# A change to a kernel

A Trainium2 kernel in Tile for eight cores. Each change is traced through the code before it is run; then its result is given, and at the end why.

## The inputs

From the reference program:

~~~python
D_MODEL = 1024
BATCH = 1
SEQ = 2048
DEPTH = 1
HEAD_DIM = 64
ATTN_WIDTH = 3 * D_MODEL // 4
N_ATTN_HEADS = ATTN_WIDTH // HEAD_DIM
CONV_WIDTH = D_MODEL - ATTN_WIDTH
MIX_WIDTH = ATTN_WIDTH + CONV_WIDTH
IN_WIDTH = 4 * ATTN_WIDTH + 4 * CONV_WIDTH
CONV_K = 3
DILATED_PATTERNS = ((128, 1), (512, 4), (2048, 16))
BLOCK = 128
ROPE_THETA = 10000.0
NORM_EPS = 1e-6
kernel_name = "hybrid_dilated_attn_shortconv_layer"
_drawn_inputs = setup_float32
def setup_float32(seed: int = 0) -> dict:
    key = jax.random.key(0)
    ks = jax.random.split(key, 6)
    x = jax.random.normal(ks[0], (BATCH, SEQ, D_MODEL), jnp.float32)
    norm_pre_g = 1.0 + 0.01 * jax.random.normal(ks[1], (D_MODEL,), jnp.float32)
    w_in = jax.random.normal(ks[2], (D_MODEL, IN_WIDTH), jnp.float32) * D_MODEL ** -0.5
    conv_w = jax.random.normal(ks[3], (CONV_K, CONV_WIDTH), jnp.float32) * CONV_K ** -0.5
    w_out = jax.random.normal(ks[4], (MIX_WIDTH, D_MODEL), jnp.float32) * MIX_WIDTH ** -0.5
    norm_post_g = 1.0 + 0.01 * jax.random.normal(ks[5], (D_MODEL,), jnp.float32)
    return {"x": x, "norm_pre_g": norm_pre_g, "w_in": w_in, "conv_w": conv_w,
            "w_out": w_out, "norm_post_g": norm_post_g}
def setup_float32(seed=0):
    import zlib
    import numpy as np
    out = dict(_drawn_inputs(seed))
    spreads = {}
    factors = {'norm_pre_g': 3.561, 'norm_post_g': 7.66}
    for name, (base, spread) in spreads.items():
        noise = np.random.default_rng([zlib.crc32(name.encode()), seed]).standard_normal(out[name].shape)
        drawn = base * np.exp(spread * noise) if base else spread * noise
        out[name] = __import__('jax').numpy.asarray(drawn.astype(out[name].dtype))
    for name, factor in factors.items():
        out[name] = (out[name] * factor).astype(out[name].dtype)
    return out
def setup_inputs():
    return {k: jnp.asarray(v).astype(jnp.bfloat16) for k, v in setup_float32(0).items()}
~~~

## The kernel

This version passes the check below. Parts that the changes do not touch are left out, as marked.

~~~python
import numpy as np
import ml_dtypes
from concourse import mybir
import concourse.bass as bass
BF = mybir.dt.bfloat16
F32 = mybir.dt.float32
ACTF = mybir.ActivationFunctionType
ALU = mybir.AluOpType
NPBF = ml_dtypes.bfloat16
SHIFT = 24.0
LO, HI = float(NPBF(np.exp(-70.0))), float(NPBF(np.exp(70.0)))
def input_shard_spec():
    return {}
def _consts():
    pos = np.arange(2048, dtype=np.float64)
    inv = 10000.0 ** (-np.arange(32, dtype=np.float64) * 2.0 / 64)
    ang = inv[:, None] * pos[None, :]
    cos = np.tile(np.cos(ang), (4, 1))
    s = np.sin(ang)
    sin = np.concatenate([-s, s, -s, s], 0)
    cs = np.stack([cos, sin], 1).astype(NPBF)
    perm = np.zeros((128, 128))
# ... lines 23 to 27 left out
    def masks(q1, q4):
        on = (q4[None] - k) % 4 == 0
        return [k <= q1[None], (k <= q4[None]) * (1 + on), k >= q1[None], (k >= q4[None]) * 1 + on, on]
# ... lines 31 to 47 left out
    hm[0, 0:2] = 0.0
    return cs, sq, maskb, sel.astype(NPBF), pair, hm
def _exact_consts():
    ang = np.arange(2048, dtype=np.float64)[:, None] * (10000.0 ** (-np.arange(32, dtype=np.float64) * 2.0 / 64))[None]
    c, s = np.cos(ang), np.sin(ang)
    rp = np.concatenate([c, c, -s, s], 1).astype(np.float32)
    qi = np.arange(128)[:, None]
    kj = np.arange(256)[None]
    ok = (qi + 128 - kj >= 0) & (qi + 128 - kj <= 128)
    mk = np.stack([ok, ok & (kj >= 128)], 0)
    return rp, np.where(mk, 0.0, -1e30).astype(np.float32), np.eye(128).astype(NPBF)
def exact_path(tc, ins, out):
# ... lines 60 to 62 left out
    qkv = nc.dram_tensor("e_qkv", [2048, 2304], BF)
    gz = nc.dram_tensor("e_gz", [2048, 1280], F32)
    uz = nc.dram_tensor("e_uz", [2050, 256], F32)
    num = nc.dram_tensor("e_num", [3, 2048, 768], F32)
    md = nc.dram_tensor("e_md", [3, 2048, 24], F32)
    with tc.sbuf_pool(name="ec", bufs=1) as ec:
        idn = ec.tile([128, 128], BF, name="e_idn")
        nc.sync.dma_start(out=idn[:], in_=id_d[:, :])
        g8 = ec.tile([128, 1024], BF, name="e_g")
        nc.sync.dma_start(out=g8[:], in_=ins["norm_pre_g"].rearrange("(o d) -> o d", o=1).broadcast_to([128, 1024]))
        gp = ec.tile([128, 1024], BF, name="e_gp")
        nc.sync.dma_start(out=gp[:], in_=ins["norm_post_g"].rearrange("(o d) -> o d", o=1).broadcast_to([128, 1024]))
        cw = ec.tile([128, 3, 256], BF, name="e_cw")
        for j in range(3):
            nc.sync.dma_start(out=cw[:, j, :], in_=ins["conv_w"][j:j + 1, :].broadcast_to([128, 256]))
        mh = ec.tile([128, 1], F32, name="e_mh")
        nc.vector.memset(mh[:], -0.5)
        zr = ec.tile([2, 256], F32, name="e_zr")
        nc.vector.memset(zr[:], 0.0)
        nc.sync.dma_start(out=uz[0:2, :], in_=zr[:])
        def rms(wkp, xt):
            sq = wkp.tile([128, 1024], F32, name="e_sq")
            ss = wkp.tile([128, 1], F32, name="e_ss")
            nc.scalar.activation(sq[:], xt, ACTF.Square, accum_out=ss[:])
            nc.vector.tensor_scalar(ss[:], ss[:], 1.0 / 1024, 1e-6, op0=ALU.mult, op1=ALU.add)
            nc.gpsimd.tensor_tensor(ss[:], ss[:], mh[:], op=ALU.pow)
            return ss
        def silu(wkp, z, n, name):
            th = wkp.tile([128, n], F32, name=name)
            nc.scalar.activation(th[:], z, ACTF.Tanh, scale=0.5)
            nc.vector.tensor_scalar(th[:], th[:], 0.5, 0.5, op0=ALU.mult, op1=ALU.add)
            nc.vector.tensor_tensor(th[:], th[:], z, op=ALU.mult)
            return th
        with tc.sbuf_pool(name="e1", bufs=1) as e1, tc.psum_pool(name="ep1", bufs=2) as ep:
            wi = e1.tile([128, 8, 4096], BF, name="e_wi")
            nc.sync.dma_start(out=wi[:], in_=ins["w_in"].rearrange("(k p) e -> p k e", p=128))
            with tc.For_i(0, 16, 1) as i:
                r0 = i * 128
                xt = e1.tile([128, 1024], BF, name="e_x")
                nc.sync.dma_start(out=xt[:], in_=x[bass.ds(r0, 128), :])
                rp = e1.tile([128, 4, 32], F32, name="e_rp")
                nc.sync.dma_start(out=rp[:], in_=rp_d[bass.ds(r0, 128), :].rearrange("p (a f) -> p a f", a=4))
                rs = rms(e1, xt[:])
                h = e1.tile([128, 1024], BF, name="e_h")
                nc.vector.scalar_tensor_tensor(h[:], xt[:], rs[:], g8[:], op0=ALU.mult, op1=ALU.mult)
                hT = e1.tile([128, 8, 128], BF, name="e_hT")
                for k in range(8):
                    tp = ep.tile([128, 128], BF, name="e_tp")
                    nc.tensor.transpose(tp[:], h[:, 128 * k:128 * k + 128], idn[:])
                    nc.vector.tensor_copy(hT[:, k, :], tp[:])
                z = e1.tile([128, 4096], F32, name="e_z")
                for e in range(8):
                    ps = ep.tile([128, 512], F32, name="e_ps")
# ... lines 116 to 118 left out
                ro = e1.tile([128, 2304], BF, name="e_ro")
                zv = z[:, 0:1536].rearrange("p (h a f) -> p h a f", a=2, f=32)
                t1 = e1.tile([128, 24, 2, 32], F32, name="e_t1")
                t2 = e1.tile([128, 24, 2, 32], F32, name="e_t2")
# ... lines 123 to 128 left out
                go = e1.tile([128, 1280], F32, name="e_go")
# ... lines 130 to 133 left out
                u = e1.tile([128, 256], F32, name="e_u")
                nc.vector.tensor_tensor(u[:], z[:, 3072:3328], z[:, 3584:3840], op=ALU.mult)
                nc.sync.dma_start(out=uz[bass.ds(r0 + 2, 128), :], in_=u[:])
        for pi, d in enumerate((1, 4, 16)):
            with tc.sbuf_pool(name=f"e2_{d}", bufs=1) as e2, tc.psum_pool(name=f"ep2_{d}", bufs=2) as ep:
                nb = 16 // d
                with tc.For_i(0, 16, 1) as u:
# ... lines 141 to 143 left out
                    def rows(t, s, c0, c1):
                        return t[bass.ds(s, 128, d), c0:c1]
                    mk = e2.tile([128, 256], F32, name="e_mk")
# ... lines 147 to 149 left out
                    qc = e2.tile([128, 2304], BF, name="e_qc")
                    nc.sync.dma_start(out=qc[:], in_=rows(qkv, cur, 0, 2304))
                    kp = e2.tile([128, 1536], BF, name="e_kp")
                    nc.sync.dma_start(out=kp[:], in_=rows(qkv, prv, 768, 2304))
                    nm = e2.tile([128, 768], F32, name="e_nm")
                    mo = e2.tile([128, 24], F32, name="e_mo")
                    for h2 in range(6):
                        tp = ep.tile([128, 3, 128], BF, name="e_tq")
                        for j, src in enumerate((qc[:, 128 * h2:128 * h2 + 128], kp[:, 128 * h2:128 * h2 + 128], qc[:, 768 + 128 * h2:896 + 128 * h2])):
                            nc.tensor.transpose(tp[:, j, :], src, idn[:])
                        qk = e2.tile([128, 3, 128], BF, name="e_qk")
                        nc.vector.tensor_copy(qk[:], tp[:])
                        for hh in range(2):
                            hd = 2 * h2 + hh
                            pr = slice(64 * hh, 64 * hh + 64)
                            sp_ = ep.tile([128, 256], F32, name="e_sp")
                            nc.tensor.matmul(sp_[:], qk[pr, 0, :], qk[pr, 1:3, :].rearrange("p a k -> p (a k)"), start=True, stop=True)
                            s = e2.tile([128, 256], F32, name="e_s")
                            nc.vector.scalar_tensor_tensor(s[:], sp_[:], 0.125, mk[:], op0=ALU.mult, op1=ALU.add)
                            nc.vector.reduce_max(mo[:, hd:hd + 1], s[:], axis=mybir.AxisListType.X)
                            ng = e2.tile([128, 1], F32, name="e_ng")
                            nc.vector.tensor_scalar(ng[:], mo[:, hd:hd + 1], -1.0, None, op0=ALU.mult)
                            p = e2.tile([128, 256], BF, name="e_p")
                            nc.scalar.activation(p[:], s[:], ACTF.Exp, bias=ng[:], accum_out=mo[:, 12 + hd:13 + hd])
                            pt = ep.tile([128, 2, 128], BF, name="e_pt")
                            for j in range(2):
                                nc.tensor.transpose(pt[:, j, :], p[:, 128 * j:128 * j + 128], idn[:])
                            pT = e2.tile([128, 2, 128], BF, name="e_pT")
                            nc.vector.tensor_copy(pT[:], pt[:])
                            op_ = ep.tile([128, 64], F32, name="e_op")
# ... lines 180 to 184 left out
        with tc.sbuf_pool(name="e3", bufs=1) as e3, tc.psum_pool(name="ep3", bufs=2) as ep:
            wo = e3.tile([128, 8, 1024], BF, name="e_wo")
            nc.sync.dma_start(out=wo[:], in_=ins["w_out"].rearrange("(k p) d -> p k d", p=128))
            with tc.For_i(0, 16, 1) as i:
                r0 = i * 128
                nm = e3.tile([128, 3, 768], F32, name="e_nm3")
                mo = e3.tile([128, 3, 24], F32, name="e_mo3")
# ... lines 192 to 194 left out
                go = e3.tile([128, 1280], F32, name="e_go3")
                nc.sync.dma_start(out=go[:], in_=gz[bass.ds(r0, 128), :])
                us = e3.tile([128, 3, 256], F32, name="e_us")
                for j in range(3):
                    nc.sync.dma_start(out=us[:, j, :], in_=uz[bass.ds(r0 + j, 128), :])
                xt = e3.tile([128, 1024], BF, name="e_x3")
                nc.sync.dma_start(out=xt[:], in_=x[bass.ds(r0, 128), :])
                mx = e3.tile([128, 12], F32, name="e_mx")
                nc.vector.tensor_tensor(mx[:], mo[:, 0, 0:12], mo[:, 1, 0:12], op=ALU.max)
                nc.vector.tensor_tensor(mx[:], mx[:], mo[:, 2, 0:12], op=ALU.max)
                w = e3.tile([128, 3, 12], F32, name="e_w")
                D = e3.tile([128, 12], F32, name="e_D")
                t = e3.tile([128, 12], F32, name="e_t")
# ... lines 208 to 216 left out
                o = e3.tile([128, 12, 64], F32, name="e_o")
# ... lines 218 to 225 left out
                mix = e3.tile([128, 1024], BF, name="e_mix")
# ... lines 227 to 232 left out
                mT = e3.tile([128, 8, 128], BF, name="e_mT")
                for k in range(8):
                    tp = ep.tile([128, 128], BF, name="e_tp3")
                    nc.tensor.transpose(tp[:], mix[:, 128 * k:128 * k + 128], idn[:])
                    nc.vector.tensor_copy(mT[:, k, :], tp[:])
                y = e3.tile([128, 1024], F32, name="e_y")
                for hf in range(2):
                    ps = ep.tile([128, 512], F32, name="e_ps3")
# ... lines 241 to 245 left out
                ot = e3.tile([128, 1024], BF, name="e_ot")
                nc.vector.tensor_tensor(ot[:], y[:], xt[:], op=ALU.add)
                nc.sync.dma_start(out=out[bass.ds(r0, 128), :], in_=ot[:])
def kernel(tc, ins, outs):
    nc = tc.nc
    out = outs[0][0]
    with tc.sbuf_pool(name="fl", bufs=1) as fl:
        bsum = fl.tile([1, 1], F32, name="bsum")
        bint = fl.tile([1, 1], mybir.dt.int32, name="bint")
        main_path(tc, ins, out, bsum, bint)
        bad = nc.values_load(bint[:], min_val=0, max_val=1)
        with tc.If(bad != 0):
            exact_path(tc, ins, out)
def main_path(tc, ins, out, bsum, bint):
# ... lines 260 to 265 left out
    pid = nc.sync.partition_id()
    pidg = nc.gpsimd.partition_id()
    pidv = nc.vector.partition_id()
    parv = (pidv % 2) * 32
# ... lines 270 to 277 left out
    ):
        xo = sb.tile([128, 2, 1024], BF, name="xo")
# ... lines 280 to 283 left out
        xh = sb.tile([8, 1024], BF, name="xh")
        hm = sb.tile([8, 1], F32, name="hm")
        cs = sb.tile([128, 2, 2048], BF, name="cs")
        sq = sb.tile([128, 2, 128], BF, name="sq")
# ... lines 288 to 290 left out
        g8 = sb.tile([14, 128], BF, name="g8")
        nc.sync.dma_start(out=g8[0:8, :], in_=ins["norm_pre_g"].rearrange("(k p) -> k p", k=8))
        nc.sync.dma_start(out=g8[8:14, :], in_=conv_w.rearrange("j (a p) -> (j a) p", p=128))
        wgc = sb.tile([128, 8, 1792], BF, name="wgc")
# ... lines 295 to 297 left out
        wqkv = sb.tile([128, 3, 8, 128], BF, name="wqkv")
        offa = nc.s_assert_within(pid * 128 - ((pid + 2) // 8) * 192, 0, 704, skip_runtime_bounds_check_because="pid is in range(8)")
        offb = (pid // 2) * 128 + 64
        def load_qkv(m):
            for o_ in (offa, offb):
                c_ = 0 if o_ is offa else 64
                nc.sync.dma_start(out=wqkv[:, m, :, c_:c_ + 64],
                                  in_=w_in[:, bass.ds(o_ + 768 * m, 64)].rearrange("(k p) e -> p k e", p=128))
        load_qkv(1)
# ... lines 307 to 309 left out
        wu = sb.tile([128, 512], BF, name="wu")
        nc.vector.memset(wu[:], 0.0)
        mh = sb.tile([128, 1], F32, name="mh")
        nc.vector.memset(mh[:], -0.5)
        nsh = sb.tile([128, 1], F32, name="nsh")
        nc.vector.memset(nsh[:], -SHIFT)
        one8 = sb.tile([8, 1], F32, name="one8")
        nc.vector.memset(one8[:], 1.0)
        V1 = sb.tile([128, 16, 192], BF, name="V1")
        V4 = sb.tile([128, 16, 192], BF, name="V4")
        nc.gpsimd.memset(V1[:, :, 64:128], 1.0)
        ho = sb.tile([128, 2, 1024], BF, name="ho")
        tl = sb.tile([1, 1], F32, name="tl")
        nc.scalar.activation(tl[:], mh[0:1, :], ACTF.Exp)
        for i in range(10):
            wps = pst.tile([128, 1024], F32, name="s")[:, 0:512]
            nc.tensor.matmul(wps[:], wu[:, 0:128], wu[:], start=True, stop=True)
        ssq = [sb.tile([128, 1], F32, name=f"ss{a}") for a in range(2)]
        rr = [sb.tile([128, 1], F32, name=f"rr{a}") for a in range(2)]
        for a in range(2):
            nc.scalar.activation(ho[:, a, :], xo[:, a, :], ACTF.Square, accum_out=ssq[a][:])
            nc.vector.tensor_scalar(rr[a][:], ssq[a][:], 1.0 / 1024, 1e-6, op0=ALU.mult, op1=ALU.add)
            nc.gpsimd.tensor_tensor(rr[a][:], rr[a][:], mh[:], op=ALU.pow)
            nc.vector.tensor_scalar(ho[:, a, :], xo[:, a, :], rr[a][:], None, op0=ALU.mult)
        gps = pst.tile([128, 14], BF, name="s")
        nc.tensor.transpose(gps[:], g8[:], ident[0:14, 0:14])
        gT = sb.tile([128, 8], F32, name="gT")
        nc.vector.tensor_copy(gT[:], gps[:, 0:8])
        cwT = sb.tile([128, 6], F32, name="cwT")
        nc.vector.tensor_scalar(cwT[:], gps[:, 8:14], 0.5, None, op0=ALU.mult)
        hT = sb.tile([128, 8, 4, 66], BF, name="hT")
        for a in range(2):
            for k4 in range(2):
                tp = pst.tile([128, 4, 128], BF, name="s") if a else pm.tile([128, 4, 128], BF, name="mm")
# ... lines 344 to 354 left out
        ev = [sb.tile([128, 8, 512], BF, name=f"ev{t}") for t in range(4)]
        rc = [None] + [sb.tile([128, 8, 64], BF, name=f"rc{t}") for t in range(1, 4)]
        rq = [sb.tile([128, 8, 32], BF, name=f"rq{u}") for u in range(2)]
        dn = [None] + [sb.tile([8, 96], BF, name=f"dn{t}") for t in range(1, 4)]
        dq = [sb.tile([8, 64 - 32 * u], BF, name=f"dq{u}") for u in range(2)]
        bad8 = sb.tile([1, 8, 5], BF, name="bad8")
        badc = sb.tile([8, 5], F32, name="badc")
        with tc.collective(replica_groups=[list(range(8))],
                           shared_outs=[e[:] for e in ev + rc[1:] + dn[1:] + rq + dq + [bad8]], sems=15) as cc:
            gate_p = sb.tile([1, 4], BF, name="gate_p")
            gate_t = sb.tile([1, 32], BF, name="gate_t")
            mb = sb.tile([128, 960], BF, name="mb")
            sel = sb.tile([8, 14, 128], BF, name="sel")
            pair = sb.tile([128, 2, 128], F32, name="pair")
            wo = sb.tile([128, 8, 1024], BF, name="wo")
            gp = sb.tile([128, 512], BF, name="gp")
            xr = sb.tile([128, 3, 512], BF, name="xr")
            gq = sb.tile([128, 256], BF, name="gq")
            xq = sb.tile([128, 2, 256], BF, name="xq")
            mq = sb.tile([128, 2, 192], BF, name="mq")
            def gather(t):
                n = cc.remote_dma_broadcast_einops(ev[t][:], hT[:, :, t, 2:66], remote_sem=cc.sems[t],
                                                   repeat="R p k f -> S p k (R f)")
                cc.wait_inc(cc.sems[t], n, acquire=[ev[t][:]])
            def load_rope(eng, h):
                eng.dma_start(out=cs[:, :, 512 * h:512 * h + 512], in_=cs_d[:, :, 512 * h:512 * h + 512])
            def load_w(eng, a, b):
                eng.dma_start(out=wgc[:, :, a:b], in_=wgc_src[:, :, a:b])
            def load_wo(a):
                nc.sync.dma_start(out=wo[:, a:a + 4, :], in_=w_out.rearrange("(k p) d -> p k d", p=128)[:, a:a + 4, :])
            def load_out():
                nc.sync.dma_start(out=pair[:], in_=pair_d[:, :, :])
                for h in range(2):
                    nc.sync.dma_start(out=gp[64 * h:64 * h + 64, :], in_=ins["norm_post_g"][512 * h:512 * h + 512].rearrange("(o d) -> o d", o=1).broadcast_to([64, 512]))
                    nc.sync.dma_start(out=xr[64 * h:64 * h + 64, :, :],
                                      in_=x[512:2048, :].rearrange("(t n) d -> n t d", t=3)[bass.ds(pid * 64, 64), :, 512 * h:512 * h + 512])
            def load_last():
                nc.sync.dma_start(out=mq[:], in_=mb_d.rearrange("u p f -> p u f")[:, :, 0:192])
                for h in range(4):
                    nc.sync.dma_start(out=gq[32 * h:32 * h + 32, :], in_=ins["norm_post_g"][256 * h:256 * h + 256].rearrange("(o d) -> o d", o=1).broadcast_to([32, 256]))
                    nc.sync.dma_start(out=xq[32 * h:32 * h + 32, :, :],
                                      in_=x[bass.ds(pid * 64, 64), 256 * h:256 * h + 256].rearrange("(u i) d -> i u d", u=2))
            ssh = sb.tile([8, 1], F32, name="ssh")
            hh = sb.tile([8, 1024], BF, name="hh")
            rh = sb.tile([8, 1], F32, name="rh")
            def halo():
                nc.scalar.activation(hh[:], xh[:], ACTF.Square, accum_out=ssh[:])
                nc.vector.tensor_scalar(rh[:], ssh[:], 1.0 / 1024, 1e-6, op0=ALU.mult, op1=ALU.add)
                nc.gpsimd.tensor_tensor(rh[:], rh[:], mh[0:8, :], op=ALU.pow)
                nc.vector.tensor_scalar(hh[:], xh[:], rh[:], hm[:], op0=ALU.mult, op1=ALU.mult)
            def halo_t():
                tph = pst.tile([128, 8, 8], BF, name="s")
                for k in range(8):
                    nc.tensor.transpose(tph[:, k, :], hh[:, 128 * k:128 * k + 128], ident[0:8, 0:8])
                nc.vector.tensor_tensor(hT[:, :, :, 0:2], tph[:].rearrange("p k (t i) -> p k t i", t=4),
                                        gT[:].unsqueeze(2).unsqueeze(3).to_broadcast([128, 8, 4, 2]), op=ALU.mult)
            sg = sb.tile([128, 6, 256], BF, name="sg")
            hTo = hT[:, :, :, 2:66]
            def silu2(dst, ps):
                th = w1.tile([128, 256], F32, name="th")
                nc.scalar.activation(th[:], ps, ACTF.Tanh, scale=0.5)
                nc.vector.scalar_tensor_tensor(dst, th[:], 1.0, ps, op0=ALU.add, op1=ALU.mult)
            def gate(i):
                ps = pst.tile([128, 1024], F32, name="s")[:, 0:512]
                for k in range(8):
                    nc.tensor.matmul(ps[:, 0:256], wgc[:, k, 128 * i:128 * i + 128], hTo[:, k], start=(k == 0), stop=(k == 7))
                silu2(sg[:, i, :], ps[:, 0:256])
            cv = sb.tile([128, 2, 256], BF, name="cv")
            def conv(a):
                def proj(c, halo):
                    ps = pm.tile([128, 512], F32, name="mm")
                    n = 264 if halo else 256
                    for k in range(8):
                        nc.tensor.matmul(ps[:, 0:n], wgc[:, k, 768 + 256 * c + 128 * a:768 + 256 * c + 128 * a + 128],
                                         hT[:, k] if halo else hTo[:, k], start=(k == 0), stop=(k == 7))
                    return ps[:, 0:n]
                ch = proj(0, True)
                chs = w1.tile([128, 264], F32, name="chs")
# ... lines 433 to 435 left out
                u = w1.tile([128, 4, 66], F32, name="u")
                nc.vector.tensor_tensor(u[:].rearrange("p t i -> p (t i)"), chs[:], c_c, op=ALU.mult)
                y = w1.tile([128, 4, 64], F32, name="y")
# ... lines 439 to 443 left out
                y2 = w1.tile([128, 256], F32, name="y2")
# ... lines 445 to 447 left out
                sgc = w1.tile([128, 256], F32, name="sgc")
# ... lines 449 to 451 left out
            K = sb.tile([128, 2048], BF, name="K")
            Qs = [sb.tile([128, 512], BF, name=f"Q{t}") for t in range(4)]
            def proj_pieces(t):
                def pr(m):
                    ps = pm.tile([128, 512], F32, name="mm")
                    for k in range(8):
                        nc.tensor.matmul(ps[:], wqkv[:, m, k, :], ev[t][:, k, :], start=(k == 0), stop=(k == 7))
                    z = wk.tile([128, 512], BF, name="z")
                    nc.scalar.activation(z[:], ps[:], ACTF.Copy)
                    t1 = wk.tile([128, 512], BF, name="t1")
                    nc.vector.tensor_tensor(t1[:], z[:], cs[:, 0, 512 * t:512 * t + 512], op=ALU.mult)
                    return z, t1
                def rot(z, t1):
                    pr_ = pst.tile([128, 1024], F32, name="s")[:, 0:512] if t < 3 else pm.tile([128, 512], F32, name="mm")
                    nc.tensor.matmul(pr_[:], perm, z[:], start=True, stop=True)
                    t2 = wk.tile([128, 512], BF, name="t2")
                    nc.vector.tensor_tensor(t2[:], pr_[:], cs[:, 1, 512 * t:512 * t + 512], op=ALU.mult)
                    return t1, t2
                zk = pr(1)
                yield
                pv = pst.tile([128, 1024], F32, name="s")[:, 0:512] if t < 3 else pm.tile([128, 512], F32, name="mm")
                def vv(j):
                    for k in range(8):
                        nc.tensor.matmul(pv[:, 128 * j:128 * j + 128], ev[t][:, k, 128 * j:128 * j + 128], wqkv[:, 2, k, :],
                                         start=(k == 0), stop=(k == 7))
                vv(0)
# ... lines 478 to 493 left out
                Q = Qs[t]
# ... lines 495 to 507 left out
            def pads(s_, n):
                for _ in range(n):
                    nc.tensor.matmul(s_[:, 0:512], wu[:, 0:128], wu[:], start=True, stop=True)
            def attn_pieces(t):
                Q = Qs[t]
                oA = po.tile([128, 512], F32, name="oA")
                oB = po.tile([128, 256], F32, name="oB")
                first = [True, True]
                QA, QB, KA, KB = Q[0:64, :], Q[64:128, :], K[0:64, :], K[64:128, :]
                def scores(blocks, nA, m, aoff, moff):
                    n, nB = len(blocks), nA // 2
                    s_ = pst.tile([128, 1024], F32, name="s")
# ... lines 520 to 523 left out
                    p = pp.tile([128, 768], BF, name="p")
# ... lines 525 to 530 left out
                def pvs(p, blocks, nA, m):
                    nB = nA // 2
                    for i, (ks, vt, qa, qb) in enumerate(blocks):
                        nc.tensor.matmul(oA[:, qa], vt[0:m, 0:128], p[0:m, nA * i:nA * i + nA], start=first[0], stop=False, skip_group_check=True)
                        first[0] = False
                    for i, (ks, vt, qa, qb) in enumerate(blocks):
                        nc.tensor.matmul(oB[:, qb], vt[0:m, 64:192], p[0:m, 512 + nB * i:512 + nB * (i + 1)], start=first[1], stop=False, skip_group_check=True)
                        first[1] = False
                S_ = slice
                c0 = 4 * t
                def d1(bs, d):
                    return [(S_(128 * (b - d), 128 * (b - d) + 128), V1[:, b - d, :], S_(128 * (b - c0), 128 * (b - c0) + 128), S_(64 * (b - c0), 64 * (b - c0) + 64)) for b in bs]
                def d4(tk):
                    return [(S_(512 * tk + r, 512 * tk + 512, 4), V4[:, 4 * tk + r, :], S_(r, 512, 4), S_(r, 256, 4)) for r in range(4)]
# ... lines 545 to 557 left out
                tA = wk.tile([128, 512], BF, name="tA")
                tB = wk.tile([128, 256], BF, name="tB")
# ... lines 560 to 568 left out
            def out_pieces(t):
                cl = wk.tile([8, 96], BF, name="cl")
                nc.vector.tensor_scalar(cl[:], dn[t][:], LO, HI, op0=ALU.max, op1=ALU.min)
                rdb = wk.tile([8, 96], BF, name="rdb")
                with nc.allow_low_precision("bf16 reciprocal of a bf16 sum"):
                    nc.vector.reciprocal(rdb[:], cl[:])
                nc.vector.tensor_copy(rc[t][64:128, 4:6, :], rc[t][0:64, 6:8, :])
                m1 = wk.tile([128, 6, 64], BF, name="m1")
                nc.vector.tensor_tensor(m1[:], rc[t][:, 0:6, :], sg[:, :, 64 * t:64 * t + 64], op=ALU.mult)
                yield
                rb = pm.tile([128, 6, 64], F32, name="mm")
                for i in range(6):
                    nc.tensor.matmul(rb[:, i, :], sel[:, i, :], rdb[:, 0:64], start=True, stop=(i >= 4), skip_group_check=True)
                    if i < 4:
                        for p in range(2):
                            nc.tensor.matmul(rb[:, i, 32 * p:32 * p + 32], sel[:, 6 + 2 * i + p, :], rdb[:, 64:96], start=False, stop=(p == 1), skip_group_check=True)
                mx = wk.tile([128, 6, 64], BF, name="mx")
                nc.vector.tensor_tensor(mx[:], m1[:], rb[:], op=ALU.mult)
                yield
                yp = pm.tile([128, 512], F32, name="mm")
                for i in (6, 7, 0, 1, 2, 3, 4, 5):
                    lhs = mx[:, i, :] if i < 6 else cv[:, i - 6, 64 * t:64 * t + 64]
                    for h in range(2):
                        nc.tensor.matmul(yp[64 * h:64 * h + 64, :], lhs, wo[:, i, 512 * h:512 * h + 512], start=(i == 6), stop=(i == 5), skip_group_check=True)
                ne = wk.tile([8, 96], BF, name="ne")
                nc.vector.scalar_tensor_tensor(ne[:], cl[:], 1.0, dn[t][:], op0=ALU.mult, op1=ALU.not_equal, accum_out=badc[:, t - 1:t])
                jk = w1.tile([128, 512], BF, name="jk")
                sy = wk.tile([128, 1], F32, name="sy")
                nc.scalar.activation(jk[:], yp[:], ACTF.Square, accum_out=sy[:])
                yield
                f0 = wk.tile([128, 512], BF, name="f0")
                nc.vector.tensor_tensor(f0[:], yp[:], gp[:], op=ALU.mult)
                p1 = pm.tile([128, 1], F32, name="mm")
                nc.tensor.matmul(p1[:], pair[:, 0, :], sy[:], start=True, stop=True)
                ry = wk.tile([128, 1], F32, name="ry")
                nc.vector.tensor_scalar(ry[:], p1[:], 1.0 / 1024, 1e-6, op0=ALU.mult, op1=ALU.add)
                nc.gpsimd.tensor_tensor(ry[:], ry[:], mh[:], op=ALU.pow)
                yield
                fo = wk.tile([128, 512], BF, name="fo")
                nc.vector.scalar_tensor_tensor(fo[:], f0[:], ry[:], xr[:, t - 1, :], op0=ALU.mult, op1=ALU.add)
                n = cc.remote_dma_broadcast_einops(ev[t][:], fo[:], remote_sem=cc.sems[8 + t], repeat="R p f -> S p R f")
                cc.wait_inc(cc.sems[8 + t], n, acquire=[ev[t][:]])
                yield
            def store(t):
                for h in range(2):
                    nc.sync.dma_start(out=out[512 * t:512 * t + 512, 512 * h:512 * h + 512].rearrange("(r i) d -> i r d", i=64),
                                      in_=ev[t][64 * h:64 * h + 64])
            def attn_last():
                Q = Qs[0]
                KA, KB, QB = K[0:64, :], K[64:128, :], Q[64:128, :]
                acc = {}
                def scores(u, blocks, m, moff):
                    n, nq = len(blocks), 64
                    res = []
                    sides = [(KA, Q[0:64, 256 * u:256 * u + 256], mq[0:m, u, moff:moff + nq])]
                    if u == 0:
                        sides.append((KB, QB, mb[0:m, moff:moff + nq]))
                    k = len(sides)
                    s_ = pst.tile([128, 1024], F32, name="s")
                    pads(s_, npad[0])
                    for i, (ks, vt, qb) in enumerate(blocks):
                        for j, (k_, q_, _) in enumerate(sides):
                            nc.tensor.matmul(s_[0:m, 512 * j + nq * i:512 * j + nq * i + nq], k_[:, ks], q_[:, qb], start=True, stop=True)
                    p = pp.tile([128, 768], BF, name="p")
                    pv = p[0:m, 0:512].rearrange("p (s q) -> p s q", s=2)[:, 0:k, 0:n * nq]
                    nc.scalar.activation(pv, s_[0:m, :].rearrange("p (s q) -> p s q", s=2)[:, 0:k, 0:n * nq], ACTF.Exp, scale=0.125, bias=nsh[0:m, :])
                    for j, (_, _, mk) in enumerate(sides):
                        a = p[0:m, 256 * j:256 * j + n * nq].rearrange("p (b q) -> p b q", b=n)
                        nc.vector.tensor_tensor(a, a, mk.unsqueeze(1).to_broadcast([m, n, nq]), op=ALU.mult)
                        res.append(p[:, 256 * j:256 * j + 256])
                    return res
                def pvs(ps, u, blocks, m):
                    nq = 64
                    for side, p in enumerate(ps):
                        key = (u, side)
                        if key not in acc:
                            acc[key] = [po.tile([128, 512 if side == 0 else 256], F32, name="oA" if side == 0 else "oB"), True]
                        o = acc[key]
                        for i, (ks, vt, qb) in enumerate(blocks):
                            nc.tensor.matmul(o[0][:, qb], vt[0:m, 64 * side:64 * side + 128], p[0:m, nq * i:nq * i + nq],
                                             start=o[1], stop=False, skip_group_check=True)
                            o[1] = False
                def send(u):
                    tA = wk.tile([128, 512], BF, name="tA")
                    nc.vector.tensor_copy(tA[0:65, 0:256], acc[(u, 0)][0][0:65, 0:256])
                    s_ = cc.sems[4 if u == 0 else 13]
                    n = cc.remote_dma_broadcast_einops(rq[u][0:64], tA[0:64, 0:256], remote_sem=s_, rearrange="R p (S f) -> S p R f")
                    n += cc.remote_dma_broadcast_einops(dq[u][:, 0:32], tA[64:65, 0:256], remote_sem=s_, rearrange="R p (S f) -> S (R p) f")
                    if u == 0:
                        tB = wk.tile([128, 256], BF, name="tB")
                        nc.scalar.activation(tB[:], acc[(0, 1)][0][:], ACTF.Copy)
                        n += cc.remote_dma_broadcast_einops(rq[0][64:128], tB[64:128, :], remote_sem=s_, rearrange="R p (S f) -> S p R f")
                        n += cc.remote_dma_broadcast_einops(dq[0][:, 32:64], tB[0:1, :], remote_sem=s_, rearrange="R p (S f) -> S (R p) f")
                        cc.wait_inc(s_, n, acquire=[rq[0][:], dq[0][:]])
                    else:
                        cc.wait_inc(s_, n, acquire=[rq[1][0:64], dq[1][:]])
                S_ = slice
                def d1(bs, d):
                    return [(S_(128 * (b - d), 128 * (b - d) + 128), V1[:, b - d, :], S_(64 * b, 64 * b + 64)) for b in bs]
                def d4(tk):
                    return [(S_(512 * tk + r, 512 * tk + 512, 4), V4[:, 4 * tk + r, :], S_(r, 256, 4)) for r in range(4)]
                kinds = [(d1(range(4), 0), 128, 0), (d1(range(1, 4), 1), 128, 128), (d4(0), 128, 64)]
                jobs = [(u,) + k for u in range(2) for k in kinds]
                ps = {}
                for i in range(len(jobs) + 2):
                    if i < len(jobs):
                        ps[i] = scores(*jobs[i])
                    if i >= 2:
                        pvs(ps.pop(i - 2), *jobs[i - 2][:3])
                    if i == len(kinds) + 1:
                        send(0)
                    if i == len(jobs) + 1:
                        send(1)
                    if i >= 1:
                        yield
            def out_last(u):
                w = 64 - 32 * u
                cl = wk.tile([8, 96], BF, name="cl")
                nc.vector.tensor_scalar(cl[:, 0:w], dq[u][:], LO, HI, op0=ALU.max, op1=ALU.min)
                if u == 0:
                    rdl.append(sb.tile([8, 96], BF, name="rdl"))
                rd = rdl[0]
                with nc.allow_low_precision("bf16 reciprocal of a bf16 sum"):
                    nc.vector.reciprocal(rd[:, 64 * u:64 * u + w], cl[:, 0:w])
                nc.vector.tensor_copy(m1x[u][64:128, :, :], rq[u][0:64, 6:8, :])
                m1 = wk.tile([128, 6, 64], BF, name="m1")
                c_ = slice(32 * u, 32 * u + 32)
                nc.vector.tensor_tensor(m1[0:64, :, 0:32], rq[u][0:64, 0:6, :], sg[0:64, :, c_], op=ALU.mult)
                nc.vector.tensor_tensor(m1[64:128, 0:4, 0:32], rq[0][64:128, u::2, :], sg[64:128, 0:4, c_], op=ALU.mult)
                nc.vector.tensor_tensor(m1[64:128, 4:6, 0:32], m1x[u][64:128, :, :], sg[64:128, 4:6, c_], op=ALU.mult)
                yield
                rb = pm.tile([128, 6, 32], F32, name="mm")
                for i in range(6):
                    nc.tensor.matmul(rb[:, i, :], sel[:, i, :], rd[:, 64 * u:64 * u + 32], start=True, stop=(i >= 4), skip_group_check=True)
                    if i < 4:
                        nc.tensor.matmul(rb[:, i, :], sel[:, 6 + 2 * i + u, :], rd[:, 32:64], start=False, stop=True, skip_group_check=True)
                mx = wk.tile([128, 6, 64], BF, name="mx")
                nc.vector.tensor_tensor(mx[:, :, 0:32], m1[:, :, 0:32], rb[:], op=ALU.mult)
                yield
                yp = pm.tile([128, 256], F32, name="mm")
                for i in (6, 7, 0, 1, 2, 3, 4, 5):
                    lhs = mx[:, i, 0:32] if i < 6 else cv[:, i - 6, c_]
                    for h in range(4):
                        nc.tensor.matmul(yp[32 * h:32 * h + 32, :], lhs, wo[:, i, 256 * h:256 * h + 256], start=(i == 6), stop=(i == 5), skip_group_check=True,
                                         tile_position=(0, 32 * h))
                ne = wk.tile([8, 96], BF, name="ne")
                nc.vector.scalar_tensor_tensor(ne[:, 0:w], cl[:, 0:w], 1.0, dq[u][:], op0=ALU.mult, op1=ALU.not_equal, accum_out=badc[:, 3 + u:4 + u])
                if u:
                    bp = pm.tile([1, 5], F32, name="mm")
                    nc.tensor.matmul(bp[:], one8[:], badc[:], start=True, stop=True)
                jk = w1.tile([128, 512], BF, name="jk")
                sy = wk.tile([128, 1], F32, name="sy")
                nc.scalar.activation(jk[:, 0:256], yp[:], ACTF.Square, accum_out=sy[:])
                f0 = wk.tile([128, 512], BF, name="f0")
                nc.vector.tensor_tensor(f0[:, 0:256], yp[:], gq[:], op=ALU.mult)
                yield
                p1 = pm.tile([128, 1], F32, name="mm")
                nc.tensor.matmul(p1[:], pair[:, 1, :], sy[:], start=True, stop=True)
                ry = wk.tile([128, 1], F32, name="ry")
                nc.vector.tensor_scalar(ry[:], p1[:], 1.0 / 1024, 1e-6, op0=ALU.mult, op1=ALU.add)
                nc.gpsimd.tensor_tensor(ry[:], ry[:], mh[:], op=ALU.pow)
                fo = wk.tile([128, 512], BF, name="fo")
                nc.vector.scalar_tensor_tensor(fo[:, 0:256], f0[:, 0:256], ry[:], xq[:, u, :], op0=ALU.mult, op1=ALU.add)
                n = cc.remote_dma_broadcast_einops(last(u), fo[:, 0:256], remote_sem=cc.sems[8 if u == 0 else 14], repeat="R p f -> S p R f")
                cc.wait_inc(cc.sems[8 if u == 0 else 14], n, acquire=[last(u)])
                if u:
                    bs = sb.tile([1, 5], BF, name="bs")
                    nc.vector.tensor_copy(bs[:], bp[:])
                    n = cc.remote_dma_broadcast_einops(bad8[:], bs[:], remote_sem=cc.sems[12], repeat="R p f -> S p R f")
                    cc.wait_inc(cc.sems[12], n, acquire=[bad8[:]])
                    nc.vector.tensor_reduce(bsum[:], bad8[:].rearrange("p r f -> p (r f)"), axis=mybir.AxisListType.X, op=ALU.add)
                    nc.vector.tensor_scalar(bint[:], bsum[:], 0.0, None, op0=ALU.is_gt)
                yield
            rdl = []
            m1x = [sb.tile([128, 2, 32], BF, name=f"m1x{u}") for u in range(2)]
            def last(u):
                return ev[0][:].rearrange("p r f -> p (r f)")[:, 2048 * u:2048 * u + 2048].rearrange("p (r f) -> p r f", r=8)
            def store_last(u):
                for h in range(4):
                    nc.sync.dma_start(out=out[0:512, 256 * h:256 * h + 256].rearrange("(r v i) d -> i v r d", v=2, i=32)[:, u],
                                      in_=last(u)[32 * h:32 * h + 32])
            with tc.manual_schedule(engines={mybir.EngineType.PE, mybir.EngineType.Pool, mybir.EngineType.SP, mybir.EngineType.DVE, mybir.EngineType.Activation}):
                A = [attn_last()] + [attn_pieces(t) for t in range(1, 4)]
                P = [proj_pieces(t) for t in range(4)]
                O = [out_pieces(t) for t in range(1, 4)]
                H = [out_last(0), out_last(1)]
                C = [conv(a) for a in range(2)]
                env = {f"{n}{i + b}": g for n, b, gs in (("A", 0, A), ("P", 0, P), ("O", 1, O), ("H", 0, H), ("C", 0, C)) for i, g in enumerate(gs)}
                def warm(n):
                    for i in range(n):
                        wps = pst.tile([128, 1024], F32, name="s")[:, 0:512]
                        nc.tensor.matmul(wps[:], wu[:, 0:128], wu[:], start=True, stop=True)
                def run(order):
                    for w in order.split():
                        if w[0] == "G":
                            gate(int(w[1]))
                        elif w == "W":
                            warm(1)
                        else:
                            next(env[w])
                gather(0)
                nc.sync.dma_start(out=gate_t[:], in_=hT[0:1, 7, 0, 2:34])
                load_qkv(2)
                load_qkv(0)
                load_rope(nc.sync, 0)
                halo()
                nc.gpsimd.tensor_copy(gate_p[:], wqkv[0:1, 2, 7, 124:128])
                gather(1)
                gather(2)
                gather(3)
                run("G0 G1 G2 P0 P0 P0 P0")
                for h in range(1, 4):
                    load_rope(nc.sync, h)
                nc.gpsimd.dma_start(out=mb[:], in_=mb_d[bass.ds(pidg % 2, 1), :, :].rearrange("o p f -> p (o f)"))
                load_w(nc.sync, 768, 1280)
                run("P1 P0 P1 P1 P1")
                halo_t()
                load_w(nc.sync, 1280, 1792)
                run("P2 P1 P2 P2 P2")
                load_w(nc.sync, 384, 768)
                nc.sync.dma_start(out=sel[:], in_=sel_d[:, :, :])
                load_wo(4)
                load_wo(0)
                load_out()
                load_last()
                run("C0 P2 A1 C0 A1 C0 A1 C0 A1 C1 A1 C1 A1")
                run("C1 A2 C1 G3 A2 P3 A2 G4 P3 A2 G5 P3 A2 O1 P3 A2 O1 P3 O1 A2")
                run("A3 O1 A3 O1")
                store(1)
                run("A3 A3 O2 A3 O2 A3 O2 A3 A3")
                run("O2 A0 O2 A0")
                store(2)
                npad[0] = 1
                run("A0 O3 A0 O3 A0 O3 A0 O3 A0 O3")
                store(3)
                run("W H0 W W H0 W H0 H0")
                store_last(0)
                warm(4)
                run("H1")
                warm(1)
                run("H1")
                warm(1)
                run("H1 H1")
                store_last(1)
                left = {k: len(list(g)) for k, g in env.items()}
                assert not any(left.values()), left
~~~

## The check

Each version is built for the chip and then run in the instruction-level simulator with its race detector on. The run must end, and the outputs must be finite and agree with the reference within bounds. A version can fail by a data race, a semaphore race, a deadlock, NaN or inf, wrong values, a read of memory that it has not written, or a refusal by the build. The simulator fills memory that was never written with NaN and refuses most reads of bytes that still belong to an earlier tile. Tile gives a tile its slot at its first write; tiles of one tag take their slots in the order in which the code first writes them, while other ready work may be reordered; a deadlock over slots is found when the kernel is built.

## Change 1, to the kernel above

~~~diff
--- before.py
+++ after.py
@@ -771,14 +771,16 @@
                 load_qkv(2)
                 load_qkv(0)
                 load_rope(nc.sync, 0)
+                nc.sync.dma_start(out=gate_t[:], in_=wqkv[0:1, 0, 7, 96:128])
+                for h in range(1, 4):
+                    load_rope(nc.sync, h)
                 halo()
                 nc.gpsimd.tensor_copy(gate_p[:], wqkv[0:1, 2, 7, 124:128])
                 gather(1)
+                nc.gpsimd.tensor_copy(gate_p[:], cs[0:1, 1, 1020:1024])
                 gather(2)
                 gather(3)
                 run("G0 G1 G2 P0 P0 P0 P0")
-                for h in range(1, 4):
-                    load_rope(nc.sync, h)
                 nc.gpsimd.dma_start(out=mb[:], in_=mb_d[bass.ds(pidg % 2, 1), :, :].rearrange("o p f -> p (o f)"))
                 load_w(nc.sync, 768, 1280)
                 run("P1 P0 P1 P1 P1")
~~~

### Trace

1. Hunk contents.
 - Added on SP: a DMA into `gate_t` [1,32] from `wqkv[0:1, 0, 7, 96:128]`, after `load_rope(nc.sync, 0)`.
 - Moved up on SP: `load_rope` for h = 1, 2, 3, writing `cs` columns 512:2048, from after the first `run` to before `halo()`.
 - Added on Pool: `tensor_copy(gate_p[:], cs[0:1, 1, 1020:1024])` between `gather(1)` and `gather(2)`.
 - No PSUM tile, pool tag, tile size or named semaphore changes.

2. The new `gate_t` DMA: shapes and contents. The source slice 96:128 is 32 bf16 elements of one partition; `gate_t` is [1,32] BF. Both are SBUF, with no cast and no transpose, so the SP queue may issue it. Who writes the source? `load_qkv(0)` runs twice inside: `o_ = offa` fills `wqkv[:, 0, :, 0:64]`, and `o_ = offb` fills `wqkv[:, 0, :, 64:128]`. Slice 96:128 at k = 7 lies in the second write, which stands two calls earlier under the same name. The bytes are therefore written before the read, given the generated read-after-write wait on that load.

3. Is that wait really needed, and present? The Trainium skill's DMA page says two DMAs on one engine's queue are not ordered in completion, so queue position alone would not suffice. The accesses are plain tile slices outside any `tile_critical`, and the dependency tracking gives SP a wait on the load's completion. `manual_schedule` fixes the order of instructions; nothing printed switches off their dependencies.

4. Does the second write of `gate_t` race with the first? The first is `nc.sync.dma_start(out=gate_t[:], in_=hT[0:1, 7, 0, 2:34])`. Both write the same 64 bytes. This is a write-after-write on one tile, tracked like any other, so the second waits for the first's completion. The first needs only local `hT` data. `gate_t` has no printed reader, so which value survives does not affect an output.

5. The moved rope loads. First trip h = 1 writes `cs[:, :, 512:1024]`, middle h = 2 writes 1024:1536, last h = 3 writes 1536:2048. Load h = 0 writes 0:512. The four are disjoint. Earlier `cs` accesses: only the tile creation and `load_rope(nc.sync, 0)` are printed. Besides the new Pool copy, later readers are `cs[:, 0, 512 * t:512 * t + 512]` and its index-1 twin in `proj_pieces(t)`. P0 reads 0:512, P1 512:1024, up to P3 1536:2048; every one now follows its load in code order, as before. Does moving ahead of P0 remove a needed wait? P0's reads touch 0:512, which no moved load writes, so there was no write-after-read to keep.

6. The new Pool copy. `cs` is [128, 2, 2048]; index 1, columns 1020:1024 gives [1,4], matching `gate_p` [1,4] BF. The columns fall at the end of load h = 1 (512:1024), which now precedes the copy in code. In the old position the load would have come after it; the move is what makes this read valid. Pool reads and writes SBUF only, so its lack of a PSUM port does not matter. Both operands sit on partition 0.

7. Two `gate_p` writers on Pool: the `wqkv` copy, then the `cs` copy. Consecutive Pool instructions do not synchronise different Q7 cores, according to the skill's GPSIMD page, but this is a write-after-write on one tile, tracked like any other, so the second copy waits for the first's completion. `gate_p` is also never read in the printed code. No unordered pair remains.

8. Could the longer waits form a cycle? On SP: first `gate_t` DMA, `load_qkv(2)`, `load_qkv(0)`, rope 0, second `gate_t` waiting on `load_qkv(0)`, then rope 1 to 3. All these need only local HBM inputs and `hT`, nothing from Pool, PE or a peer core. On Pool: `halo`'s `pow` waits on DVE, whose input comes from ACT on `xh`; the first copy waits on `load_qkv(2)`; then comes `gather(1)`; the new copy waits on rope 1. None of rope 1's predecessors waits for any gather's arrival. So every core eventually issues `gather(2)` and `gather(3)`, merely later, if those sends sit on Pool.

9. Semaphores of the collective. `gather(t)` uses `cc.sems[t]` with its own `wait_inc`; the order 0, 1, 2, 3 is unchanged, and no count changes. A late peer delays the arrival at `ev[2]`, read first by P2, and changes nothing else. `halo` writes `hh`, not `hT`; `halo_t`, which writes `hT[:, :, :, 0:2]`, stays after all gathers, which read 2:66.

10. Left out in part: `proj_pieces`, `attn_pieces`, `conv`, `scores`, `_consts`; the diff alters none of their lines. Space is unchanged: no tile is added.

11. Weighing: the riskiest new access is Pool's read of `cs[0:1, 1, 1020:1024]`, closed by the moved `load_rope(nc.sync, h)` at h = 1 standing ahead of it. The added waits look like deliberate pacing of DMA traffic before the later gathers, and form no cycle. The forecast is a pass.

Verdict before the run: it passes the check (chance of passing: 94 in 100).

### Result

The version passed the check.

## Why change 1 passed

A near version failed with a data race:

~~~text
concourse.bass_interp.WorkerRaceCondition: Worker process crashed during simulation: 1 (exit code 1), 2 (exit code 1), 3 (exit code 1), 4 (exit code 1), 5 (exit code 1), 6 (exit code 1), 7 (exit code 1)
Worker 1 raised bass_rust.RaceCondition: Multi-core race on ev1_235: prior op issued by core 0, current op issued by core 7 (detected on core 0)
WRITE(ev1_235) without proper synchronization with prior op READ(ev1_235) which is core 0 Pool instruction #11, but this WRITE is only synchronized with core 0 Pool instructions through #10.
[cut]
~~~

From that version to this one:

~~~diff
--- before.py
+++ after.py
@@ -778,5 +778,5 @@
                 nc.gpsimd.tensor_copy(gate_p[:], wqkv[0:1, 2, 7, 124:128])
                 gather(1)
-                nc.gpsimd.tensor_copy(gate_p[:], ev[1][0:1, 7, 508:512])
+                nc.gpsimd.tensor_copy(gate_p[:], cs[0:1, 1, 1020:1024])
                 gather(2)
                 gather(3)
~~~

The riskiest access is the new Pool read. The moved `load_rope(nc.sync, h)` keeps it right. At h = 1 it writes `cs` columns 512:1024 before `gate_p` takes columns 1020:1024, and Tile makes the copy wait for that load. `cs` is absent from `shared_outs` and is no printed broadcast's destination, so no peer writes it. No printed line after the copy writes `cs` either.

The near version read `ev[1][0:1, 7, 508:512]` at the same place. `ev[1]` is shared: `gather(1)` fills it, and `out_pieces(1)` later broadcasts `fo` into every core's `ev[1]`. The message reports core 7's WRITE of `ev1_235` as ordered behind core 0's Pool only through #10, while the READ is Pool #11. The message names no source line, but the versions differ only in that copy, so #11 is that copy. A read of `ev[1]` after `gather(1)` waits for the full announced count, so the gather's own writes have landed by then; the only later printed broadcast into `ev[1]` is that of `fo`. The rule, from the message, is that a peer's write needs synchronisation reaching past this core's read.

The projection matmuls also read `ev[1]` in the passing kernel. Likely their results, sent through `rc[1]` and `dn[1]`, carry that order to the peer; the sending lines are left out. The copy's result in `gate_p` has no printed reader, so no printed data sent to a peer depends on it. Reading `cs` leaves no remote write to order.

On a chip. No chip run of this version is shown, and a pass in the simulator leaves that open.

The trace in hindsight. The forecast was right. Step 6 decided it, with the load of columns 512:1024 ahead of the copy. Step 8 is false in "nothing from Pool, PE or a peer core": the first `gate_t` DMA reads `hT`, which the left-out lines evidently fill from PE transposes of `ho`, scaled by `rr` from a Pool `pow`. Those instructions stand earlier and depend on none of the moved lines, so they close no cycle. Step 9 is too narrow in "changes nothing else": `gather(3)` also follows the new copy, so a late core can delay the arrival at `ev[3]` too. The trace never asked whether a peer writes the bytes that the new Pool copy reads, which is the fault of the near version. Step 8 left open whether the sends sit on Pool, and the left-out lines were set aside in step 10. The result settles that this version neither deadlocks nor races in the simulator.

To carry over. When a Pool copy with an unread result is added between gathers, check whether its source is a buffer that peers write later; if so, find what carries the read's completion to those peers, since a local wait before the read does not.
